# A change to a kernel

A Trainium2 kernel in raw Bass. Each change is traced through the code before it is run; then its result is given, and at the end why.

## The inputs

From the reference program:

~~~python
D_MODEL = 1024
BATCH = 1
SEQ = 512
DEPTH = 1
HEAD_DIM = 64
NA_HEADS = 8
NB_HEADS = 8
NB_KV_HEADS = 2
GRID_W = 64
NA_KH_MAX = 8
NA_KW = 16
WIN = 128
BLOCK = 128
ROPE_THETA = 10000.0
D_FF = 2816
EPS = 1e-6
WIDTH_A = NA_HEADS * HEAD_DIM
WIDTH_BQ = NB_HEADS * HEAD_DIM
WIDTH_BKV = NB_KV_HEADS * HEAD_DIM
D_IN = 3 * WIDTH_A + WIDTH_BQ + 2 * WIDTH_BKV + 2 * D_MODEL
SPLITS = (WIDTH_A, 2 * WIDTH_A, 3 * WIDTH_A,
          3 * WIDTH_A + WIDTH_BQ,
          3 * WIDTH_A + WIDTH_BQ + WIDTH_BKV,
          3 * WIDTH_A + WIDTH_BQ + 2 * WIDTH_BKV,
          3 * WIDTH_A + WIDTH_BQ + 2 * WIDTH_BKV + D_MODEL)
DEPTH_2 = 2
N_MIXERS = 2
CONV_K = 4
M_INNER = 2 * D_MODEL
M_HEADS = 4
M_DV = M_INNER // M_HEADS
M_DK = M_DV // 2
M_CHUNK = 64
R_WIDTH = 3 * D_MODEL // 2
R_BLOCKS = 8
R_BS = R_WIDTH // R_BLOCKS
LRU_C = 8.0
N_A = (DEPTH_2 + 1) // 2
N_B = DEPTH_2 // 2
_drawn_inputs = setup_inputs
def setup_inputs(seed=0):
    out = dict(first_inputs(seed))
    for name, value in second_inputs(seed + 1).items():
        if name != "x":
            out[name + "_2"] = value
    return out
def setup_inputs(seed=0):
    import zlib
    import numpy as np
    out = dict(_drawn_inputs(seed))
    spreads = {}
    factors = {'ffn1_norm': 3.975,
     'mix_norm': 8.0,
     'na_rpb': 5.038,
     'sink_logit': 8.0,
     'ffn2_norm': 4.755,
     'm_conv_b_2': 3.162,
     'm_b_i_2': 64.0,
     'm_skip_2': 3.59,
     'r_b_a_2': 55.734,
     'r_b_x_2': 29.102,
     'm_norm_w_2': 3.101}
    for name, (base, spread) in spreads.items():
        noise = np.random.default_rng([zlib.crc32(name.encode()), seed]).standard_normal(out[name].shape)
        drawn = base * np.exp(spread * noise) if base else spread * noise
        out[name] = __import__('jax').numpy.asarray(drawn.astype(out[name].dtype))
    for name, factor in factors.items():
        out[name] = (out[name] * factor).astype(out[name].dtype)
    return out
~~~

## The kernel

This version passes the check below. Parts that the changes do not touch are left out, as marked.

~~~python
import math
from contextlib import ExitStack, contextmanager
import concourse.bass as bass
from concourse import mybir
F32 = mybir.dt.float32
F32R = mybir.dt.float32r
ACT = mybir.ActivationFunctionType
ALU = mybir.AluOpType
AX_X = mybir.AxisListType.X
P = 128
T = 512
D = 1024
# ... lines 13 to 17 left out
EPS = 1e-6
# ... lines 19 to 22 left out
M_DK = 256
# ... lines 24 to 26 left out
F_PLAIN = 6
N_SP = 8
N_DOWN = 4
N_GR = N_SP + N_DOWN
U_FFN = 2 * F_PLAIN + DC
# ... lines 32 to 72 left out
HALF_LAST = (6, 7)
# ... lines 74 to 77 left out
V_FFN1, V_MIX, V_FFN2, V_FINAL, V_LN0, V_LN1, V_FINAL2 = (8 * k for k in range(7))
# ... lines 79 to 84 left out
V_ALL = V_PAIR + 4 * V_PER_PAIR
# ... lines 86 to 129 left out
class Lin:
    def __init__(self, c, m=0, i=None):
        self.c, self.m, self.i = c, m, i
    def __add__(self, k):
        return Lin(self.c + k, self.m, self.i)
    def v(self, scale=1):
        return self.c * scale if self.i is None else self.i * (self.m * scale) + self.c * scale
    def half(self):
        return Lin(self.c // 2, self.m // 2, self.i)
    @property
    def slot(self):
        assert self.m % 2 == 0
        return self.c % 2
class Steps:
    def __init__(self, engine, sem):
        self.engine, self.sem, self.at = engine, sem, Lin(0)
# ... lines 146 to 162 left out
SP_SEQ = sp_products()
N_PROD = len(SP_SEQ)
SP_AT = {kp: j for j, kp in enumerate(SP_SEQ)}
# ... lines 166 to 173 left out
def build_program(nc, x_in, w_in, mat_in, vec_in, bias_in, rope_in, maskb_in, ident_in, causal_in, out):
    ctx = ExitStack()
    with ctx:
        def sb(name, shape, dt=F32, scope=ctx):
            return scope.enter_context(nc.sbuf_tensor(name, shape, dt))
        def sem(name):
            return ctx.enter_context(nc.semaphore(name))
        vecs = sb("vecs", [P, V_ALL])
# ... lines 182 to 185 left out
        gg = sb("gg", [P, DC])
# ... lines 187 to 189 left out
        with ExitStack() as s:
            sq = sb("sq", [P, 2, T], F32, s)
        sums_r = sb("sums_r", [P, 2, T], F32R)
        sums_hi, sums_lo = sums_r[:, 0, :], sums_r[:, 1, :]
        sumsq = sb("sumsq", [P, T])
# ... lines 195 to 199 left out
        u_hi = sb("u_hi", [P, DC, T], F32R)
        u_lo = sb("u_lo", [P, DC, T], F32R)
        with ExitStack() as s:
# ... lines 203 to 213 left out
            with ExitStack() as s2:
# ... lines 215 to 218 left out
                with ExitStack() as s3:
                    uf = sb("uf", [P, DC, T], F32, s3)
                    with ExitStack() as s4:
# ... lines 222 to 225 left out
                        sqb = sb("sqb", [P, 2, T], F32, s4)
                        sumsqb = sb("sumsqb", [P, T], F32, s4)
# ... lines 228 to 332 left out
        lo_ready = sem("lo_ready")
        unit_used = sem("unit_used")
        half_used = sem("half_used")
# ... lines 336 to 341 stand in the diff
        rms_ready = sem("rms_ready")
        rstd_ready = sem("rstd_ready")
        u_hi_ready = sem("u_hi_ready")
# ... lines 345 to 362 left out
        xs_sum = sem("xs_sum")
# ... lines 364 to 468 left out
            return m2[:, :] if k == 2 else m4[:, :] if k == 4 else mx[:, p % 2, :]
        def quarter(t, kh, half):
            return t[:, 4 * kh:4 * kh + 4, half]
        def combo(t, k):
            return t[:, k, :].rearrange("p (k t) -> p k t", k=4)
        def hid_store(g):
            return hid_f[:, g, :]
        def hid_quarter(g, kh, half):
            at = 2048 * half + 1024 * kh
            return hid_store(g)[:, at:at + 1024].rearrange("p (k t) -> p k t", k=4)
        def hid_pair(p, half):
            return hid_store(p // 4).rearrange("p (h c k t) -> p h c k t", h=2, c=2, k=4)[:, half, :, p % 4, :]
        def spare(k):
            if k == T1:
                return sq[:, :, :].rearrange("p a t -> p (a t)").rearrange("p (k t) -> p k t", k=4)
            return quarter(blocks_f[:, 0 if k == T3 else 1, :, :], 0, H2)
        def x_block(p, row, half):
            c0 = 4 * ((p - N_SP) % 2) + 2 * row
# ... lines 487 to 489 left out
        def block_summed(f, g, order):
            return 4 * (3 * f + g + 1) + order
# ... lines 492 to 495 left out
        PER_F = F_PLAIN + 2 * N_SP
        QUARTERS = ((0, H1), (1, H1), (1, H2))
        T1, T2, T3, T4 = range(4)
# ... lines 499 to 542 left out
        def _(pe):
# ... lines 544 to 610 left out
            def norm_stat(q):
                if q == 0:
                    pe.wait_ge(sq_added, 9)
                    pe.wait_ge(consts, 5)
                    nc.tensor.matmul(stat[:, :], ones[:, :], sumsq[:, :], start=True, stop=True).then_inc(stat_ready, 1)
# ... lines 616 to 619 left out
            def pair_product(f, j):
# ... lines 621 to 623 left out
                pe.wait_ge(m_lo, N_PROD * f + j + 1)
                if j == 0:
                    pe.wait_ge(combo_lo, 21 * f + 7)
                if p in (N_SP, N_SP + 2):
                    pe.wait_ge(combo_lo, refilled(f, (p - N_SP) // 2, k))
# ... lines 629 to 950 left out
            def linear_chunk(k, *name):
                product(bank[linear_bank(*name)][:, :], [(k, u_hi[:, k, :], u_lo[:, k, :])], unit_of(*name), k == DC - 1,
# ... lines 953 to 960 left out
            linear_chunk(0, "X", 0, 0)
            pe.wait_ge(u_lo_ready, DC * 3 + DC)
# ... lines 963 to 969 stand in the diff
                            nc.tensor.matmul(bank[b][:, :], ones[:, :], sumsqb[:, :], start=True, stop=False)
                        nc.tensor.matmul(bank[b][:, :], ones_r[:, :], sums_hi, start=b == 4, stop=False)
# ... lines 972 to 1109 left out
            def last_stat(h):
                pe.wait_ge(tokens_summed, h + 1)
                for t, b in enumerate(STAT_LAST[h]):
                    nc.tensor.matmul(bank[b][:, 0:1], sumsq[:, (2 * h + t) * P:(2 * h + t + 1) * P], ones[:, 0:1], start=True, stop=False)
                pe.wait_ge(tokens_squared, 2 * h + 2)
                for t, b in enumerate(STAT_LAST[h]):
                    ins = nc.tensor.matmul(bank[b][:, 0:1], sq[:, 1, (2 * h + t) * P:(2 * h + t + 1) * P], ones[:, 0:1],
# ... lines 1117 to 1140 left out
        def _(act):
            act.dma_start(vecs[:, 0:DC], vec_in[:, 0:DC]).then_inc(gains_loaded, 16)
            load_x(act, 0)
            def split_raw(n):
                act.wait_ge(raw_loaded[n.slot], (n.half() + 1).v(16))
                if n.i is not None or n.c >= 2:
                    act.wait_ge(unit_used, (n + (-1)).v())
                nc.scalar.activation(w_hi[:, n.slot, :], w_raw[:, n.slot, :], ACT.Copy).then_inc(hi_ready, 1)
            def norm_chunk(q, m, nu, gcol):
                act.wait_ge(sq_added, m.v() + 9 * q if m.i is not None else 9 * q + m.c)
                if nu is not None:
                    col = vecs[:, bass.ds(m.v() + gcol, 1)] if m.i is not None else vecs[:, gcol + m.c:gcol + m.c + 1]
                    nc.scalar.activation(at_chunk(u_hi, m), at_chunk(x, m), ACT.Copy, scale=col).then_inc(u_hi_ready, 1)
                nc.scalar.activation(sq[:, m.slot:m.slot + 1, :], at_chunk(x, m), ACT.Square).then_inc(sq_ready, 1)
            def at_chunk(t, m):
                return t[:, bass.ds(m.v(), 1), :] if m.i is not None else t[:, m.c:m.c + 1, :]
            def sums_high(added):
                act.wait_ge(sq_added, added)
                nc.scalar.activation(sums_hi, sumsq[:, :], ACT.Copy).then_inc(sums_hi_ready, 1)
# ... lines 1160 to 1171 stand in the diff
                    nc.scalar.activation(gate_act[:, :], gate[:, :], ACT.Silu).then_inc(gate_acted, 1)
                def hid_high(i):
                    act.wait_ge(hid_ready, f * PER_F + i + 1)
                    nc.scalar.activation(hid_hi[:, i:i + 1, :], hid[:, :].unsqueeze(1), ACT.Copy).then_inc(hid_hi_ready, 1)
                if f > 0:
                    sums_high(27)
# ... lines 1178 to 1200 left out
                with act.Fori(3 if f == 0 else 1, F_PLAIN) as i:
# ... lines 1202 to 1207 left out
                    nc.scalar.activation(hid_hi[:, bass.ds(i, 1), :], hid[:, :].unsqueeze(1), ACT.Copy).then_inc(hid_hi_ready, 1)
                pairs_high(f, u0, q_next, nu_next, gcol)
            def pairs_high(f, u0, q_next, nu_next, gcol):
                down, u_next = u0 + 2 * F_PLAIN, u0 + U_FFN
                def mat_high(j):
                    k, p = SP_SEQ[j]
                    q = N_GR * f + p
                    if k in (1, 7):
                        act.wait_ge(m1_loaded[p % 2], 32 * (q // 2) + (16 if k == 1 else 32))
                    if k == 2:
                        act.wait_ge(m2_loaded, 16 * (q + 1))
                    if k == 4:
                        act.wait_ge(m4_loaded, 16 * (q + 1))
                    if k in (5, 6, 3):
                        act.wait_ge(mx_loaded[p % 2], 64 * (q // 2) + {5: 32, 6: 48, 3: 64}[k])
                    if j == 0:
                        act.wait_ge(combo_lo, 21 * f + 7)
                    if SP_SLOT_FREE[j] is not None:
                        act.wait_ge(m_used, N_PROD * f + SP_SLOT_FREE[j] + 1)
                    if j in (2, 3):
                        act.wait_ge(unit_used, down + DC - 3 + j)
                    nc.scalar.activation(slot_of(w_hi, w_hi2, j), product_source(k, p), ACT.Copy).then_inc(m_hi, 1)
                def combo_high(k, order):
                    act.wait_ge(xs_sum, block_summed(f, -1, order))
                    nc.scalar.activation(xs_hi[:, k, :], xs[:, k, :], ACT.Copy).then_inc(combo_hi, 1)
                def quarter_high(k):
# ... lines 1234 to 1236 left out
                    nc.scalar.activation(quarter(u_hi, kh, half), quarter(uf, kh, half), ACT.Copy).then_inc(combo_hi, 1)
                def ran(k, p):
                    act.wait_ge(m_used, N_PROD * f + SP_AT[k, p] + 1)
                def snap_p1(p):
# ... lines 1241 to 1243 left out
                    nc.scalar.activation(acc[:, p % 2, 0, :], bank[SP_BANKS[0][p % 2]][:, :], ACT.Copy).then_inc(snapped, 1)
                def snap_p6(p):
# ... lines 1246 to 1248 left out
                    nc.scalar.activation(acc[:, p % 2, 1, :], bank[SP_BANKS[0][p % 2]][:, :], ACT.Copy).then_inc(snapped, 1)
                def snap_p7(p):
# ... lines 1251 to 1253 left out
                    nc.scalar.activation(part3[:, p % 2, :], bank[SP_BANKS[0][p % 2]][:, :], ACT.Copy).then_inc(snapped, 1)
                def silu_first(p):
# ... lines 1256 to 1258 left out
                    nc.scalar.activation(ga1[:, :], bank[SP_BANKS[0][p % 2]][:, :], ACT.Silu, scale=-1.0).then_inc(gate_acted, 1)
                def silu_second(p):
                    act.wait_ge(c_ready, 3 * (N_SP * f + p) + 2)
                    nc.scalar.activation(part3[:, p % 2, :], part3[:, p % 2, :], ACT.Silu, scale=-1.0).then_inc(gate_acted, 1)
                def refill_high(k, g):
                    ran(k, N_SP - 1 + 2 * g)
                    if k <= 3:
                        kh, half = QUARTERS[k - 1]
                        act.wait_ge(hid_ready, hids(f, 4 * g + 3, 2))
                        ins = nc.scalar.activation(quarter(u_hi, kh, half), hid_quarter(g, kh, half == H2), ACT.Copy)
                    elif k == 4:
                        act.wait_ge(xs_sum, block_summed(f, g, 4))
# ... lines 1271 to 1277 stand in the diff
                    for k, p in (SP_SEQ[j - 5], SP_SEQ[j - 4]):
                        if p in (N_SP - 1, N_SP + 1) and (k == 4) == ((k, p) == SP_SEQ[j - 5]):
                            refill_high(k, (p - N_SP + 1) // 2)
                def square(m):
# ... lines 1282 to 1289 stand in the diff
                    act.wait_ge(x_added, reads(f, k, p))
# ... lines 1291 to 1296 stand in the diff
                        else:
                            two_squares(c)
                for m in range(DC - 2):
                    if m < 4:
                        combo_high((T1, T3, T2, T4)[m], m + 1)
# ... lines 1302 to 1304 left out
                for j in range(4):
                    mat_high(j)
                snap_p1(0)
                mat_high(4)
                mat_high(5)
                snap_p6(0)
                mat_high(6)
                mat_high(7)
                mat_high(8)
                snap_p7(0)
                snap_p1(1)
                mat_high(9)
                silu_second(0)
                mat_high(10)
                mat_high(11)
                silu_first(0)
                for p in range(1, N_SP):
                    at = SP_AT[1, p + 1]
                    mat_high(at)
                    snap_p6(p)
                    mat_high(at + 1)
                    refills(at + 1)
                    mat_high(at + 2)
                    refills(at + 2)
                    snap_p7(p)
                    mat_high(at + 3)
                    silu_second(p)
                    if p < N_SP - 1:
                        snap_p1(p + 1)
                    refills(at + 3)
                    mat_high(at + 4)
                    refills(at + 4)
                    mat_high(at + 5)
                    refills(at + 5)
                    silu_first(p)
                    mat_high(at + 6)
# ... lines 1341 to 1356 stand in the diff
                nc.scalar.activation(u_hi[:, m, :], x[:, m, :], ACT.Copy, scale=vecs[:, V_FFN1 + m:V_FFN1 + m + 1]).then_inc(u_hi_ready, 1)
            act.wait_ge(raw_loaded[0], 16)
            for half, ready in ((slice(0, 4 * P), first_hi), (slice(4 * P, 8 * P), hi_ready)):
                nc.scalar.activation(w_hi[:, 0, half], w_raw[:, 0, half], ACT.Copy).then_inc(ready, 1)
# ... lines 1361 to 1364 left out
            act.dma_start(vecs[:, DC:V_ALL], vec_in[:, DC:V_ALL]).then_inc(vec_loaded, 16)
            act.wait_ge(raw_loaded[1], 16)
            for half, ready in ((slice(0, 4 * P), first_hi), (slice(4 * P, 8 * P), hi_ready)):
                nc.scalar.activation(w_hi[:, 1, half], w_raw[:, 1, half], ACT.Copy).then_inc(ready, 1)
# ... lines 1369 to 1371 left out
            sums_high(18)
# ... lines 1373 to 1379 left out
            for t in range(4):
                nc.scalar.activation(v_a[:, t, :], bank[3 + t][:, :], ACT.Copy, scale=rstd_col[:, t:t + 1]).then_inc(va_ready, 1)
            for k in range(5):
# ... lines 1383 to 1386 left out
                for b in range(4):
                    s0, d0 = 32 * (b ^ 1), 32 * b
                    ins = nc.scalar.activation(swapped[d0:d0 + 32, k % 2, :], bank[Lin(G_MIX + 8 + k).slot][s0:s0 + 32, :], ACT.Copy)
                ins.then_inc(swapped_ready, 1)
            split_raw(Lin(U_MIX + 19))
            def attended_hi(q):
                act.wait_ge(attended, 4 * q + 4)
                y = ya_hi if q < 4 else yb_hi
                if q < 4:
                    dst = y[:, q, :].rearrange("p (r j c) -> p j r c", j=4, r=8)
                    nc.scalar.activation(dst, bank[3].rearrange("p (j r c) -> p j r c", j=4, r=8), ACT.Copy).then_inc(att_hi_ready, 1)
                else:
                    nc.scalar.activation(y[:, q - 4, :], bank[3][:, :], ACT.Copy).then_inc(att_hi_ready, 1)
            for t in range(N_PAIRS + 2):
                if t >= 6 and t % 4 == 2:
                    attended_hi(t // 4 - 1)
                if t >= 2:
# ... lines 1404 to 1412 left out
                    nc.scalar.activation(prob_t[:, s % 2, :, 0:nk], src, ACT.Copy).then_inc(prob_t_ready, 1)
                if t == 1:
                    act.wait_ge(vb_turned, 1)
                    nc.scalar.activation(v_b[:, :, :], bank[2].rearrange("p (t c) -> p t c", t=4), ACT.Copy).then_inc(vb_ready, 1)
# ... lines 1417 to 1434 left out
            for c in range(DC):
# ... lines 1436 to 1439 left out
                nc.scalar.activation(merged_hi[:, c, :], merged[:, c % 2, :], ACT.Copy).then_inc(merged_hi_ready, 1)
# ... lines 1441 to 1449 left out
            def x_hi(h, c):
# ... lines 1451 to 1453 left out
                nc.scalar.activation(xm_hi[:, c, :], xm[:, c % 2, 3:T + 3], ACT.Copy).then_inc(xm_hi_ready, 1)
            def x_silu(h, c):
# ... lines 1456 to 1458 left out
                nc.scalar.activation(xch[:, c, :], xc[:, h % 2, c, :], ACT.Copy).then_inc(xc_hi_ready, 1)
            def q_or_k(which, h):
                act.wait_ge(unit_used, unit_of(which, h).c + 1)
                end, dst, n, scale = (q_end, q_hi, T, M_DK ** -0.5) if which == "Q" else (k_end, k_hi, T - P, 1.0)
                for e in range(2):
                    b = bank[linear_bank(which, h, e)]
                    nc.scalar.activation(end[:, e, :], b[:, T - P:T], ACT.Copy, scale=scale)
                    nc.scalar.activation(dst[:, e, :], b[:, 0:n], ACT.Copy, scale=scale).then_inc(qk_hi_ready, 1)
# ... lines 1467 to 1485 left out
            def v_copies(h):
                act.wait_ge(unit_used, unit_of("V", h, 1).c + 1)
                for t in range(4):
                    dst = v_hi[:, t, :] if t < 3 else v_m[:, :]
                    nc.scalar.activation(dst, bank[V_BANKS[t]][:, :], ACT.Copy).then_inc(v_m_ready, 1)
            def weights_hi(h):
                act.wait_ge(s_ready, 4 * h + 4)
                for si in range(3):
                    act.wait_ge(sw_ready, 4 * h + si + 1)
                    part = slice(SW_AT[si], SW_AT[si + 1])
                    nc.scalar.activation(sw_hi[:, part], sw[:, part], ACT.Copy).then_inc(sw_hi_ready, 1)
            def den_square(h):
                act.wait_ge(den_ready, h + 1)
                nc.scalar.activation(den[:, :], bank[3][:, :], ACT.Square, scale=(4 * EPS) ** 0.5).then_inc(den_squared, 1)
            def hsum_high(h):
                act.wait_ge(h_summed, h + 1)
                nc.scalar.activation(hsum_hi, hsum[:, :], ACT.Copy).then_inc(hsum_hi_ready, 1)
            def variance_high(h):
                act.wait_ge(h_squared, 4 * h + 4)
                nc.scalar.activation(hsum_hi, hsum[:, :], ACT.Copy).then_inc(hsum_hi_ready, 1)
            def squares(h):
                for c in range(4):
# ... lines 1508 to 1510 left out
                    nc.scalar.activation(sq[:, c % 2, :], hh[:, c, :], ACT.Square).then_inc(h_sq_ready, 1)
            def head_rms(h):
                act.wait_ge(m_stat, 2 * h + 2)
                nc.scalar.activation(den[:, :], bank[3][:, :], ACT.Sqrt, scale=1.0 / M_DV).then_inc(m_rms, 1)
            def y_hi(h, c):
# ... lines 1516 to 1522 stand in the diff
            hi("X", 0, 2)
            hi("X", 0, 3)
            act.wait_ge(f_abs_ready, 1)
            nc.scalar.activation(g_rows[3][:, :], g_rows[2][:, :], ACT.Exp, scale=-1.0).then_inc(gates_act, 1)
# ... lines 1527 to 1550 left out
            nc.scalar.activation(rms[:, :], bank[4][:, :], ACT.Sqrt, bias=eps[:, 0:1], scale=1.0 / (EPS * D)).then_inc(rms_ready, 1)
# ... lines 1552 to 1666 left out
            def rc_hi_part(p, c):
                act.wait_ge(rconv_ready, 3 * p + c + 1)
                nc.scalar.activation(rc_hi[:, c, :], rc[:, c, :], ACT.Copy).then_inc(rc_hi_ready, 1)
            def r_gate(p):
                act.wait_ge(unit_used, U_PAIR0 + U_PAIR * p + 7)
                for c in range(3):
                    nc.scalar.activation(rgate[:, p % 2, c, :], bank[RR_BANKS[c]][:, :], ACT.Sigmoid,
                                         bias=vecs[:, V_PAIR + V_PER_PAIR * p + 15 + c:V_PAIR + V_PER_PAIR * p + 16 + c]).then_inc(rgates, 1)
            def i_gate(p):
# ... lines 1676 to 1678 left out
                for c in range(3):
                    nc.scalar.activation(igate[:, c, :], bank[RI_BANKS[c]][:, :], ACT.Sigmoid,
                                         bias=vecs[:, V_PAIR + V_PER_PAIR * p + 18 + c:V_PAIR + V_PER_PAIR * p + 19 + c]).then_inc(rgates, 1)
# ... lines 1682 to 1684 left out
            def decay_tanh(p, c):
                act.wait_ge(rgates, 6 * p + 3)
                nc.scalar.activation(decay[:, c, :], rgate[:, p % 2, c, :], ACT.Exp, scale=rate[:, 3, 3 * p + c:3 * p + c + 1]).then_inc(r_act, 1)
                if p > 0:
                    act.wait_ge(ry_lo_ready, 3 * (p - 1) + c + 1)
                nc.scalar.activation(tanh[:, c, :], rgate[:, p % 2, c, :], ACT.Tanh, scale=rate[:, 4, 3 * p + c:3 * p + c + 1]).then_inc(r_act, 1)
# ... lines 1691 to 1696 left out
            def ry_hi_part(p, c):
# ... lines 1698 to 1701 left out
                nc.scalar.activation(ry_hi[:, 3 * p + c, :], tanh[:, c, :], ACT.Copy).then_inc(ry_hi_ready, 1)
            for p in range(4):
                if p > 0:
                    r_hi(p, 1)
                    i_gate(p - 1)
                    if p > 1:
# ... lines 1708 to 1714 stand in the diff
                else:
                    for c in range(3):
                        g_silu(p - 1, c)
# ... lines 1718 to 1730 left out
                if p == 0:
                    act.wait_ge(rate_dve, 1)
                    nc.scalar.activation(rate[:, 1, :], rate[:, 0, :], ACT.Exp, scale=-1.0).then_inc(rate_act, 1)
# ... lines 1734 to 1763 left out
            for m in range(DC - 2):
# ... lines 1765 to 1767 left out
                if m in POOL_LAST:
                    act.wait_ge(sq_ready, DC * 6 + m + 1)
                    nc.scalar.activation(x[:, m, :], x[:, m, :], ACT.Copy, scale=vecs[:, V_FINAL2 + m:V_FINAL2 + m + 1])\
                      .then_inc(gain_ready, 1)
# ... lines 1772 to 1778 stand in the diff
                nc.scalar.activation(rms_col[:, 2 * h:2 * h + 2], sums, ACT.Sqrt, bias=eps[:, 0:1], scale=1.0 / D)\
                  .then_inc(rms_ready, 1)
            act.wait_ge(rcol_ready, 4)
            nc.scalar.activation(rstd[:, TOKENS[1]], bank[GAIN_LAST[2]][:, 0:T // 2], ACT.Copy).then_inc(rstd_copied, 1)
        @block.vector
        def _(dve):
            step = Steps(dve, vec_step)
            nc.vector.memset(ones[:, :], 1.0).then_inc(consts, 1)
            nc.vector.memset(eps[:, 0:1], EPS).then_inc(consts, 1)
            nc.vector.memset(eps[:, 1:2], EPS * EPS).then_inc(consts, 1)
# ... lines 1789 to 1792 left out
            def at_chunk(t, m):
                return t[:, bass.ds(m.v(), 1), :] if m.i is not None else t[:, m.c:m.c + 1, :]
            def split_lo(n):
                dve.wait_ge(hi_ready, (n + 1).v())
                nc.vector.tensor_tensor(w_lo[:, n.slot, :], w_raw[:, n.slot, :], w_hi[:, n.slot, :].bitcast(F32), ALU.subtract)\
                  .then_inc(lo_ready, 1)
# ... lines 1799 to 1802 left out
            def scaled(dst, g, b=None):
                return nc.vector.tensor_tensor(dst, bank[g.slot if b is None else b][:, :], rstd[:, :], ALU.mult)
            def u_lo_chunk(nu, m, gcol, g=None):
                dve.wait_ge(u_hi_ready, m.v() + 8 * nu + 1 if m.i is not None else 8 * nu + m.c + 1)
                g = vecs if g is None else g
                col = g[:, bass.ds(m.v() + gcol, 1)] if m.i is not None else g[:, gcol + m.c:gcol + m.c + 1]
                nc.vector.scalar_tensor_tensor(at_chunk(u_lo, m), at_chunk(x, m), col, at_chunk(u_hi, m).bitcast(F32),
                                               ALU.mult, ALU.subtract).then_inc(u_lo_ready, 1)
            def sums_low(k):
                dve.wait_ge(sums_hi_ready, k)
                lo_part(sums_lo, sumsq[:, :], sums_hi).then_inc(sums_lo_ready, 1)
# ... lines 1814 to 1817 left out
            def add_to_x(m, g, factor, b=None):
                nc.vector.scalar_tensor_tensor(at_chunk(x, m), bank[g.slot if b is None else b][:, :].unsqueeze(1), factor, at_chunk(x, m),
                                               ALU.mult, ALU.add).then_inc(bank_read, 1)
# ... lines 1821 to 1892 left out
            def combo_sum(k, f):
                b11, b12, b21, b22 = [quarter(uf, kh, half) for kh in range(2) for half in (H1, H2)]
                dve.wait_ge(uf_ready, DC * (f + 1))
                if k == T2:
                    dve.wait_ge(xs_sum, block_summed(f, -1, 1))
                if k == T4:
                    dve.wait_ge(xs_sum, block_summed(f, -1, 3))
                if k in (T1, T3):
                    left, right = {T1: (b11, b12), T3: (b22, b12)}[k]
                    nc.vector.tensor_tensor(combo(xs, k), left, right, ALU.subtract).then_inc(xs_sum, 1)
                else:
                    left, right = {T2: (combo(xs, T1), b22), T4: (combo(xs, T2), b21)}[k]
                    nc.vector.scalar_tensor_tensor(combo(xs, k), left, -1.0, right, ALU.mult, ALU.subtract).then_inc(xs_sum, 1)
            def pairs_low(f, u0, g0, nu_next, gcol, g_next):
                down, g_down, u_next = u0 + 2 * F_PLAIN, g0 + 2 * F_PLAIN, u0 + U_FFN
                def mat_low(j):
                    k, p = SP_SEQ[j]
                    dve.wait_ge(m_hi, N_PROD * f + j + 1)
# ... lines 1911 to 1914 left out
                def quarter_low(k):
                    kh, half = QUARTERS[k]
                    dve.wait_ge(combo_hi, 21 * f + (4, 6, 7)[k])
                    lo_part(quarter(u_lo, kh, half), quarter(uf, kh, half), quarter(u_hi, kh, half)).then_inc(combo_lo, 1)
                def ran(k, p):
                    dve.wait_ge(m_used, N_PROD * f + SP_AT[k, p] + 1)
                def up_first(p):
                    ran(2, p)
                    dve.wait_ge(snapped, 3 * (N_SP * f + p) + 1)
                    nc.vector.tensor_tensor(acc[:, p % 2, 0, :], bank[SP_BANKS[1][p % 2]][:, :], acc[:, p % 2, 0, :], ALU.add)\
                      .then_inc(c_ready, 1)
                def gate_second(p):
                    ran(5, p)
                    dve.wait_ge(snapped, 3 * (N_SP * f + p) + 3)
                    nc.vector.tensor_tensor(part3[:, p % 2, :], bank[SP_BANKS[2][p % 2]][:, :], part3[:, p % 2, :], ALU.add)\
                      .then_inc(c_ready, 1)
                def up_second(p):
                    ran(3, p)
                    dve.wait_ge(snapped, 3 * (N_SP * f + p) + 2)
                    nc.vector.tensor_tensor(acc[:, p % 2, 1, :], bank[SP_BANKS[2][p % 2]][:, :], acc[:, p % 2, 1, :], ALU.add)\
                      .then_inc(c_ready, 1)
                def hid_first(p):
                    dve.wait_ge(c_ready, 3 * (N_SP * f + p) + 1)
# ... lines 1938 to 1940 left out
                def hid_second(p):
                    dve.wait_ge(c_ready, 3 * (N_SP * f + p) + 3)
# ... lines 1943 to 1945 left out
                def block_sum(t, g):
                    b11, b12, b21, b22 = [hid_quarter(g, kh, half) for kh in range(2) for half in range(2)]
                    dve.wait_ge(hid_ready, hids(f, 4 * g + 3, 2))
                    if t in (T1, T3):
                        if g > 0:
                            dve.wait_ge(combo_lo, refilled(f, g - 1, {T1: 5, T3: 7}[t]))
                        ins = nc.vector.tensor_tensor(spare(t), b11 if t == T1 else b22, b12, ALU.subtract)
                    elif t == T2:
                        dve.wait_ge(xs_sum, block_summed(f, g, 1))
# ... lines 1955 to 1961 stand in the diff
                    dve.wait_ge(combo_hi, refilled(f, g, k))
                    if k <= 3:
                        kh, half = QUARTERS[k - 1]
                        ins = lo_part(quarter(u_lo, kh, half), hid_quarter(g, kh, half == H2), quarter(u_hi, kh, half))
                    elif k == 4:
                        ins = lo_part(xs_lo[:, T4, :], xs[:, T4, :], xs_hi[:, T4, :])
                    else:
                        t = {5: T1, 6: T2, 7: T3}[k]
                        ins = lo_part(combo(xs_lo, t), spare(t), combo(xs_hi, t))
                    ins.then_inc(combo_lo, 1)
                def refills(j):
                    for k, p in (SP_SEQ[j - 5], SP_SEQ[j - 4]):
                        if p in (N_SP - 1, N_SP + 1) and (k == 4) == ((k, p) == SP_SEQ[j - 5]):
                            refill_low(k, (p - N_SP + 1) // 2)
                def block4(j):
                    k, p = SP_SEQ[j]
                    if k == 4 and p in (N_SP - 1, N_SP + 1):
                        block_sum(T4, (p - N_SP + 1) // 2)
                def x_read(j):
                    k, p = SP_SEQ[j]
                    if p >= N_SP:
                        ran(k, p)
                        row, half, factor = {1: (0, H1, 0.5), 2: (0, H1, 0.5), 6: (0, H2, 0.5), 3: (0, H2, 0.5),
                                             7: (1, H2, -0.5), 5: (1, H2, -0.5), 4: (1, H1, -0.5)}[k]
                        o = bank[SP_BANKS[{2: 1, 5: 2, 3: 2}.get(k, 0)][p % 2]]
# ... lines 1987 to 1992 stand in the diff
                for m in range(DC):
                    if m < 2:
                        combo_sum((T2, T4)[m], f)
                    if 1 <= m < 5:
                        combo_low((T1, T3, T2, T4)[m - 1], m)
                    if 3 <= m < 6:
                        quarter_low(m - 3)
                    if m < DC - 2:
                        split_lo(Lin(down + 2 + m))
# ... lines 2002 to 2015 left out
                for p in range(1, N_SP):
                    at = SP_AT[1, p + 1]
# ... lines 2018 to 2024 left out
                    if p == 5:
                        block_sum(T1, 0)
                    mat_low(at + 3)
# ... lines 2028 to 2034 stand in the diff
                    mat_low(at + 5)
# ... lines 2036 to 2042 stand in the diff
                    hid_second(p)
                for j in range(SP_AT[1, N_SP + 1], SP_AT[2, N_GR - 1] + 2):
# ... lines 2045 to 2074 stand in the diff
                    step.wait()
                    ins = nc.vector.scalar_tensor_tensor(dst, src[:, c, j:j + T], w(j), dst, ALU.mult, ALU.add)
                    if j < 3:
# ... lines 2078 to 2086 left out
            for m in range(DC):
                u_lo_chunk(0, Lin(m), V_FFN1)
            halves_lo(1)
            dve.wait_ge(vec_loaded, 16)
            nc.vector.tensor_tensor(gg[:, :], vecs[:, V_FINAL:V_FINAL + DC], vecs[:, V_LN0:V_LN0 + DC], ALU.mult).then_inc(gg_ready, 1)
            ffn(0, 0, 1, V_MIX, U_FFN1, G_FFN1)
            for m in range(4):
# ... lines 2094 to 2096 left out
                split_lo(n + 2)
# ... lines 2098 to 2101 left out
                nc.vector.tensor_tensor(qk_a[:, m, :].rearrange("p (j r c) -> p j r c", j=4, r=8),
                                        bank[HELD_BANKS[m] if m < 2 else g.slot][:, :].rearrange(by_window, j=4, r=8),
# ... lines 2104 to 2116 left out
            for k in range(5):
# ... lines 2118 to 2120 left out
                nc.vector.tensor_tensor(qk_b[:, k, :], bank[g.slot][:, :], rope[:, 0, :], ALU.mult).then_inc(bank_read, 1)
# ... lines 2122 to 2126 left out
                nc.vector.tensor_tensor(qk_b[:, k, :], qk_b[:, k, :], rot_sin[:, :], ALU.add).then_inc(rotated, 1)
# ... lines 2128 to 2192 left out
            for c in range(DC):
# ... lines 2194 to 2202 left out
                nc.vector.tensor_tensor(merged[:, c % 2, :], branch[:, 0, :], branch[:, 1, :], ALU.add).then_inc(merged_ready, 1)
# ... lines 2204 to 2230 left out
            def x_conv(h, c):
                dve.wait_ge(bank_read, evicted("X", h, c))
                col = V_HEAD + V_PER_HEAD * h
                convolve(xc[:, h % 2, c, :], xm, lambda j: vecs[:, col + 4 * c + j:col + 4 * c + j + 1],
                         vecs[:, col + 16 + c:col + 17 + c], c % 2).then_inc(conv_ready, 1)
# ... lines 2236 to 2251 left out
            def q_or_k_lo(which, h):
                top, dst, n, scale = (q_hi, q_lo, T, M_DK ** -0.5) if which == "Q" else (k_hi, k_lo, T - P, 1.0)
# ... lines 2254 to 2372 left out
            nc.vector.tensor_scalar(cum_f[:, :], e_row[:, :], math.log(4 * EPS), -70.0, ALU.add, ALU.max).then_inc(gates_dve, 1)
# ... lines 2374 to 2666 left out
            for k in range(DC - 1, 2 * DC - 2):
# ... lines 2668 to 2672 left out
                if k == DC - 1:
                    for m in HALF_LAST:
                        unit_done(Lin(U_ROUT + m))
                        nc.vector.scalar_tensor_tensor(x[:, m, :], bank[ROUT_BANKS[m]][:, :], 1.0, x[:, m, :], ALU.mult, ALU.add)                          .then_inc(part_added, 1)
            def add_tokens(m, h):
                dve.wait_ge(tokens_done, 2 * h + m - HALF_LAST[0] + 1)
                nc.vector.scalar_tensor_tensor(x[:, m, TOKENS[h]], bank[TOKEN_BANKS[h][m - HALF_LAST[0]]][:, TOKENS[h]], 1.0, x[:, m, TOKENS[h]],
                                               ALU.mult, ALU.add).then_inc(tokens_added, 1)
# ... lines 2681 to 2683 left out
            def last_scaled(m, h):
# ... lines 2685 to 2687 left out
                else:
                    nc.vector.scalar_tensor_tensor(xt, xt, vecs[:, V_FINAL2 + m:V_FINAL2 + m + 1], gain, ALU.mult, ALU.mult)\
# ... lines 2690 to 2708 left out
        def _(pool):
            step = Steps(pool, pool_step)
            def norm_sum(q, chunks=DC):
                if q > 0:
                    pool.wait_ge(stat_ready, q)
# ... lines 2714 to 2720 stand in the diff
                    pool.dma_start(dst, mat_in[4 * (N_GR * f + p) + k]).then_inc(sem, 16)
                def add(dst, p, k, sem):
                    pool.dma_start(dst, mat_in[4 * (N_GR * f + p) + k], accum_op=ALU.add).then_inc(sem, 16)
                def split(k, p):
                    pool.wait_ge(m_lo, N_PROD * f + SP_AT[k, p] + 1)
# ... lines 2726 to 2733 left out
                def s1(p):
                    pool.wait_ge(mx_loaded[p % 2], 64 * ((N_GR * f + p) // 2) + 16)
                    add(mx[:, p % 2, :], p, 3, mx_loaded[p % 2])
                def s2(p):
                    split(5, p)
                    add(mx[:, p % 2, :], p, 0, mx_loaded[p % 2])
                def s3(p):
                    split(1, p)
                    add(m1[:, p % 2, :], p, 2, m1_loaded[p % 2])
                def s4(p):
                    split(6, p)
                    add(mx[:, p % 2, :], p, 1, mx_loaded[p % 2])
# ... lines 2746 to 2807 left out
            norm_sum(2)
            pool.wait_ge(unit_used, U_FFN2)
            load_matrices(1)
# ... lines 2811 to 2822 stand in the diff
                pool.dma_start(nm[:, h % 2, :], gate_rows[h:h + 1, :].to_broadcast([P, T])).then_inc(nm_loaded, 16)
            def load_floor(h):
                pool.dma_start(fl[:, :], gate_rows[4 + h:5 + h, :].to_broadcast([P, T])).then_inc(fl_loaded, 16)
            def mask(h):
                pool.wait_ge(nm_loaded, 16 * (h + 1))
                nc.gpsimd.tensor_tensor(nmask[:, :].rearrange("p (s t) -> p s t", s=4), nm[:, h % 2, :].rearrange("p (s t) -> p s t", s=4),
                                        causal[:, :].unsqueeze(1).to_broadcast([P, 4, P]), ALU.add).then_inc(nmask_ready, 1)
# ... lines 2830 to 2839 left out
            for h in range(M_HEADS):
# ... lines 2841 to 2847 left out
                step(nc.gpsimd.tensor_tensor(hsum[:, :], hh[:, 0, :], hh[:, 1, :], ALU.add))
                pool.wait_ge(h_ready, 4 * h + 3)
                step.wait()
                step(nc.gpsimd.tensor_tensor(hsum[:, :], hsum[:, :], hh[:, 2, :], ALU.add))
                pool.wait_ge(h_ready, 4 * h + 4)
                step.wait()
                nc.gpsimd.tensor_tensor(hsum[:, :], hsum[:, :], hh[:, 3, :], ALU.add).then_inc(h_summed, 1)
# ... lines 2855 to 2861 left out
                for c in range(4):
# ... lines 2863 to 2865 left out
                    nc.gpsimd.tensor_tensor(hsum[:, :], den[:, :] if c == 0 else hsum[:, :], sq[:, c % 2, :], ALU.add)\
# ... lines 2867 to 2878 left out
                        pool.wait_ge(g_ready, 3 * p + c + 1)
                        pool.wait_ge(h_scanned, 3 * p + c + 1)
                        nc.gpsimd.tensor_tensor(tanh[:, c, :], rgate[:, p % 2, c, :], g_act[:, c, :], ALU.mult).then_inc(ry_ready, 1)
# ... lines 2882 to 2888 stand in the diff
            for m in POOL_LAST:
                nc.gpsimd.tensor_tensor(x[:, m, TOKENS[1]], x[:, m, TOKENS[1]], rstd[:, TOKENS[1]], ALU.mult).then_inc(pool_out, 1)
def blocks(w, pairs):
    import numpy as np
    u = np.zeros((P, UB * P), np.float32)
    for k, (r, c) in enumerate(pairs):
# ... lines 2895 to 2915 left out
    for part in range(4):
# ... lines 2917 to 2958 left out
    for part in range(2):
# ... lines 2960 to 2993 left out
        col, part = V_HEAD + h * V_PER_HEAD, slice(h * M_DV, (h + 1) * M_DV)
# ... lines 2995 to 3001 left out
        col, part = V_PAIR + p * V_PER_PAIR, slice(p * 3 * P, (p + 1) * 3 * P)
# ... lines 3003 to 3052 left out
~~~

## The check

Each version is built for the chip and then run in the instruction-level simulator with its race detector on. The run must end, and the outputs must be finite and agree with the reference within bounds. A version can fail by a data race, a semaphore race, a deadlock, NaN or inf, wrong values, a read of memory that it has not written, or a refusal by the build. The simulator fills memory that was never written with NaN and refuses most reads of bytes that still belong to an earlier tile. The race detector takes semaphore waits and drains, with what follows from them, as order. Queue order serves between TensorE's matmuls and transposes, except in the row-tile case below; on another engine it does not order a compute instruction's write after an earlier compute instruction's read, whatever the distance. It also counts as data races, when nothing orders them, two engines on one PSUM bank and 32-partition quadrant, reads included; two matmuls from different row tiles of one tiling mode into one bank and quadrant; and two Pool instructions in which different Q7 cores both read or both write the same 16 partitions, the cores being counted from each operand's start partition. A wait on an engine's compute instruction covers its earlier compute instructions. Most reads of SBUF or PSUM bytes last written under another tensor's name are refused, padding included.

## Change 1, to the kernel above

~~~diff
--- before.py
+++ after.py
@@ -336,6 +336,7 @@
         bank_read = sem("bank_read")
         sq_ready = sem("sq_ready")
         sq_added = sem("sq_added")
+        sqb_added = sem("sqb_added")
         sums_hi_ready = sem("sums_hi_ready")
         sums_lo_ready = sem("sums_lo_ready")
         stat_ready = sem("stat_ready")
@@ -963,7 +964,7 @@
             linear_chunk(DC - 1, "G")
             for k in range(1, DC):
                 if k == 6:
-                    pe.wait_ge(sq_added, 45)
+                    pe.wait_ge(sqb_added, 7)
                     pe.wait_ge(sums_lo_ready, 3)
                     for b in (3, 4):
                         if b == 3:
@@ -1160,12 +1161,6 @@
             def norm_rms(q):
                 act.wait_ge(stat_ready, q + 1)
                 nc.scalar.activation(rms[:, :], stat[:, :], ACT.Sqrt, bias=eps[:, 0:1], scale=1.0 / D).then_inc(rms_ready, 1)
-            def double_chunk(m):
-                act.wait_ge(sq_added, 27 + m.v(2))
-                nc.scalar.activation(at_chunk(u_hi, m), at_chunk(x, m), ACT.Copy, scale=gg[:, bass.ds(m.v(), 1)]).then_inc(u_hi_ready, 1)
-                nc.scalar.activation(sq[:, m.slot:m.slot + 1, :], at_chunk(x, m), ACT.Square, scale=EPS ** 0.5).then_inc(sq_ready, 1)
-                nc.scalar.activation(sqb[:, m.slot:m.slot + 1, :], at_chunk(x, m), ACT.Square,
-                                     scale=vecs[:, bass.ds(m.v() + V_FINAL, 1)]).then_inc(sq_ready, 1)
             def ffn(f, q, q_next, nu_next, gcol, u0, g0):
                 def gate_silu(i):
                     act.wait_ge(bank_read, g0 + 2 * i + 3)
@@ -1271,7 +1266,7 @@
                         ins = nc.scalar.activation(xs_hi[:, T4, :], xs[:, T4, :], ACT.Copy)
                     else:
                         t = {5: T1, 6: T2, 7: T3}[k]
-                        act.wait_ge(xs_sum, block_summed(f, g, {T1: 1, T3: 2, T2: 3}[t]))
+                        act.wait_ge(xs_sum, block_summed(f, g, {T1: 1, T2: 2, T3: 3}[t]))
                         ins = nc.scalar.activation(combo(xs_hi, t), spare(t), ACT.Copy)
                     ins.then_inc(combo_hi, 1)
                 def refills(j):
@@ -1282,8 +1277,10 @@
                     act.wait_ge(sq_added, 9 * q_next + m)
                     nc.scalar.activation(sq[:, m % 2, :], x[:, m, :], ACT.Square).then_inc(sq_ready, 1)
                 def two_squares(m):
-                    act.wait_ge(sq_added, 27 + 2 * m)
+                    act.wait_ge(sq_added, 27 + m)
                     nc.scalar.activation(sq[:, m % 2, :], x[:, m, :], ACT.Square, scale=EPS ** 0.5).then_inc(sq_ready, 1)
+                    if m >= 2:
+                        act.wait_ge(sqb_added, max(1, m - 2))
                     nc.scalar.activation(sqb[:, m % 2, :], x[:, m, :], ACT.Square,
                                          scale=vecs[:, V_FINAL + m:V_FINAL + m + 1]).then_inc(sq_ready, 1)
                 def two_chunks(m, k, p):
@@ -1291,6 +1288,7 @@
                     for c in (m, m + 1):
                         g = vecs[:, gcol + c:gcol + c + 1] if f == 0 else gg[:, c:c + 1]
                         nc.scalar.activation(u_hi[:, c, :], x[:, c, :], ACT.Copy, scale=g).then_inc(u_hi_ready, 1)
+                def squares_of_two(m):
                     for c in (m, m + 1):
                         if f == 0:
                             square(c)
@@ -1341,16 +1339,20 @@
                 for j in range(SP_AT[1, N_SP + 1], SP_AT[2, N_GR - 1] + 2):
                     mat_high(j)
                     refills(j)
-                mat_high(N_PROD - 2)
                 act.wait_ge(m_used, N_PROD * f + SP_LAST_IN[0] + 1)
                 split_raw(Lin(u_next))
                 two_chunks(0, 3, N_GR - 2)
+                mat_high(N_PROD - 2)
+                squares_of_two(0)
                 mat_high(N_PROD - 1)
                 two_chunks(2, 3, N_GR - 2)
+                squares_of_two(2)
                 act.wait_ge(m_used, N_PROD * f + SP_LAST_IN[1] + 1)
                 split_raw(Lin(u_next + 1))
                 two_chunks(4, 3, N_GR - 1)
+                squares_of_two(4)
                 two_chunks(6, 4, N_GR - 1)
+                squares_of_two(6)
             def start_high(m):
                 if m < 2 or m % 2 == 0:
                     act.wait_ge(x_loaded[m if m < 2 else m // 2 + 1], 16)
@@ -1516,7 +1518,7 @@
                 act.wait_ge(y_ready, 4 * h + c + 1)
                 dst = yh if h < M_HEADS - 1 else xch
                 nc.scalar.activation(dst[:, c, :], hh[:, c, :], ACT.Copy).then_inc(y_hi_ready, 1)
-            sums_high(45)
+            sums_high(36)
             hi("X", 0, 1)
             act.wait_ge(stat_ready, 4)
             nc.scalar.activation(rms[:, :], bank[3][:, :], ACT.Sqrt, bias=eps[:, 1:2], scale=1.0 / D).then_inc(rms_ready, 1)
@@ -1708,7 +1710,7 @@
                         for c in range(3):
                             ry_hi_part(p - 2, c)
                 if p == 0:
-                    sums_high(54)
+                    sums_high(45)
                 r_hi(p, 2)
                 if p == 0:
                     norm_rms(5)
@@ -1772,7 +1774,7 @@
             for h in range(2):
                 for k, m in enumerate(HALF_LAST):
                     act.wait_ge(tokens_added, 2 * h + k + 1)
-                    act.wait_ge(sq_added, 9 * 6 + m)
+                    act.wait_ge(sq_added, 9 * 5 + m)
                     nc.scalar.activation(sq[:, k, TOKENS[h]], x[:, m, TOKENS[h]], ACT.Square).then_inc(tokens_squared, 1)
                 act.wait_ge(stat_ready, 7 + h)
                 sums = banks[:, STAT_LAST[h][0]:STAT_LAST[h][1] + 1, 0:1].rearrange("p a b -> p (a b)")
@@ -1955,7 +1957,7 @@
                         ins = nc.vector.scalar_tensor_tensor(spare(T2), spare(T1), -1.0, b22, ALU.mult, ALU.subtract)
                     else:
                         ran(4, N_SP - 1 + 2 * g)
-                        dve.wait_ge(xs_sum, block_summed(f, g, 3))
+                        dve.wait_ge(xs_sum, block_summed(f, g, 2))
                         ins = nc.vector.scalar_tensor_tensor(combo(xs, T4), spare(T2), -1.0, b21, ALU.mult, ALU.subtract)
                     ins.then_inc(xs_sum, 1)
                 def refill_low(k, g):
@@ -1987,6 +1989,14 @@
                         dst = x_block(p, row, half)
                         nc.vector.scalar_tensor_tensor(dst, o[:, :].rearrange("p (c t) -> p c t", c=2), factor, dst,
                                                        ALU.mult, ALU.add).then_inc(x_added, 1)
+                def two_low(m):
+                    for c in (m, m + 1):
+                        u_lo_chunk(nu_next, Lin(c), gcol, g_next)
+                def second_sums(m):
+                    for c in (m, m + 1):
+                        dve.wait_ge(sq_ready, 24 + 2 * c + 2)
+                        dve.wait_ge(sqb_added, c - 1)
+                        nc.vector.tensor_tensor(sumsqb[:, :], sumsqb[:, :], sqb[:, c % 2, :], ALU.add).then_inc(sqb_added, 1)
                 def down_add(m):
                     unit_done(Lin(down + m))
                     add_to_x(Lin(m), Lin(g_down + m), 0.5)
@@ -2028,7 +2038,7 @@
                     x_read(at)
                     refills(at + 3)
                     if p == 5:
-                        block_sum(T3, 0)
+                        block_sum(T2, 0)
                     mat_low(at + 4)
                     x_read(at + 1)
                     refills(at + 4)
@@ -2036,7 +2046,7 @@
                     refills(at + 5)
                     hid_first(p)
                     if p == 5:
-                        block_sum(T2, 0)
+                        block_sum(T3, 0)
                     mat_low(at + 6)
                     block4(at + 2)
                     up_second(p)
@@ -2045,30 +2055,34 @@
                     mat_low(j)
                     x_read(j - 3)
                     block4(j - 4)
+                    if j == SP_AT[2, N_SP + 1]:
+                        block_sum(T1, 1)
+                    if j == SP_AT[1, N_SP + 2]:
+                        block_sum(T2, 1)
+                    if j == SP_AT[4, N_SP + 1]:
+                        block_sum(T3, 1)
                     refills(j)
-                    if j == SP_AT[6, N_SP + 1]:
-                        block_sum(T1, 1)
-                    if j == SP_AT[2, N_SP + 1]:
-                        block_sum(T3, 1)
-                    if j == SP_AT[7, N_SP + 1]:
-                        block_sum(T2, 1)
+                split_lo(Lin(u_next))
+                x_read(N_PROD - 5)
                 mat_low(N_PROD - 2)
-                x_read(N_PROD - 5)
-                split_lo(Lin(u_next))
-                for m in range(2):
-                    u_lo_chunk(nu_next, Lin(m), gcol, g_next)
+                two_low(0)
+                x_read(N_PROD - 4)
                 mat_low(N_PROD - 1)
-                x_read(N_PROD - 4)
-                for m in range(2, 4):
-                    u_lo_chunk(nu_next, Lin(m), gcol, g_next)
+                if f == 1:
+                    dve.wait_ge(sq_ready, 28)
+                    nc.vector.tensor_tensor(sumsqb[:, :], sqb[:, 0, :], sqb[:, 1, :], ALU.add).then_inc(sqb_added, 1)
                 x_read(N_PROD - 3)
+                two_low(2)
                 x_read(N_PROD - 2)
                 split_lo(Lin(u_next + 1))
-                for m in range(4, 6):
-                    u_lo_chunk(nu_next, Lin(m), gcol, g_next)
+                if f == 1:
+                    second_sums(2)
+                two_low(4)
                 x_read(N_PROD - 1)
-                for m in range(6, 8):
-                    u_lo_chunk(nu_next, Lin(m), gcol, g_next)
+                two_low(6)
+                if f == 1:
+                    second_sums(4)
+                    second_sums(6)
             def convolve(dst, src, w, b, c):
                 step(nc.vector.tensor_scalar(dst, src[:, c, 0:T], w(0), b, ALU.mult, ALU.add))
                 for j in range(1, 4):
@@ -2714,7 +2728,7 @@
                 nc.gpsimd.memset(sumsq[:, :], 0.0).then_inc(sq_added, 1)
                 for m in range(chunks):
                     pool.wait_ge(sq_ready, DC * q + m + 1)
-                    pool.wait_ge(sq_added, 9 * q + m + 1)
+                    pool.wait_ge(sq_added, 9 * (q if q < 4 else q - 1) + m + 1)
                     nc.gpsimd.tensor_tensor(sumsq[:, :], sumsq[:, :], sq[:, m % 2, :], ALU.add).then_inc(sq_added, 1)
             def load_matrices(f):
                 def load(dst, p, k, sem):
@@ -2811,12 +2825,10 @@
             pool.wait_ge(stat_ready, 3)
             pool.wait_ge(hid_ready, hids(1, N_SP - 1, 1))
             nc.gpsimd.memset(sumsq[:, :], 0.0).then_inc(sq_added, 1)
-            nc.gpsimd.memset(sumsqb[:, :], 0.0).then_inc(sq_added, 1)
             for m in range(DC):
-                for k, (total, part) in enumerate(((sumsq, sq), (sumsqb, sqb))):
-                    pool.wait_ge(sq_ready, 24 + 2 * m + k + 1)
-                    pool.wait_ge(sq_added, 27 + 2 + 2 * m + k)
-                    nc.gpsimd.tensor_tensor(total[:, :], total[:, :], part[:, m % 2, :], ALU.add).then_inc(sq_added, 1)
+                pool.wait_ge(sq_ready, 24 + 2 * m + 1)
+                pool.wait_ge(sq_added, 27 + 1 + m)
+                nc.gpsimd.tensor_tensor(sumsq[:, :], sumsq[:, :], sq[:, m % 2, :], ALU.add).then_inc(sq_added, 1)
             pool.wait_ge(stat_ready, 5)
             pool.dma_start(causal[:, :], causal_in).then_inc(causal_loaded, 16)
             def load_neg_max(h):
@@ -2882,7 +2894,7 @@
             norm_sum(6, HALF_LAST[0])
             for h in range(2):
                 pool.wait_ge(tokens_squared, 2 * h + 1)
-                pool.wait_ge(sq_added, 9 * 6 + 1 + HALF_LAST[0])
+                pool.wait_ge(sq_added, 9 * 5 + 1 + HALF_LAST[0])
                 nc.gpsimd.tensor_tensor(sumsq[:, TOKENS[h]], sumsq[:, TOKENS[h]], sq[:, 0, TOKENS[h]], ALU.add).then_inc(tokens_summed, 1)
             pool.wait_ge(gain_ready, len(POOL_LAST))
             pool.wait_ge(rstd_copied, 1)
~~~

### Trace

1. The diff, hunk by hunk.
 - New semaphore `sqb_added`. PE waits `sqb_added` 7 in place of `sq_added` 45.
 - `double_chunk` is removed from ACT.
 - `refill_high` and T4 of `block_sum` renumber their `xs_sum` waits to the order T1, T2, T3, T4.
 - `two_squares` waits 27 + m on `sq_added` and, for m >= 2, waits on `sqb_added`. `squares_of_two` is split out of `two_chunks`, and the ACT tail is reordered.
 - `sums_high(45)` becomes 36 and `sums_high(54)` becomes 45. The ACT token squares wait 9 * 5 + m.
 - On DVE, `two_low` and `second_sums` are new, `block_sum` calls move, the tail is reordered, and DVE now writes `sumsqb` from `sqb`.
 - On Pool, `norm_sum` waits 9 * (q if q < 4 else q - 1) + m + 1. The `sumsqb` memset and its adds go. The token sums wait 9 * 5 + 1 + HALF_LAST[0].

2. `xs_sum` order. `block_summed` gives 4 * (3f + g + 1) + order. For g = 0, DVE now issues T1 (p == 5), then T2, then T3, later T4, so the counts are 1, 2, 3, 4. ACT waits {T1: 1, T2: 2, T3: 3}. T2 reads `spare(T1)` after count 1, and T4 reads `spare(T2)` after count 2. These values match.

3. Does T2 of g = 1 overwrite `spare(T2)` before its g = 0 readers finish? After the `hid_ready` wait that all share, T1 and T3 wait on `combo_lo`; T2 waits only on `xs_sum`. T3's wait used to stand before T2. T2 is now issued at j == SP_AT[1, N_SP + 2]. PE waits `refilled(f, 0, k)` before product (k, N_SP), and DVE's `x_read` runs `ran(k, p)` for products through j - 3. If (6, N_SP) lies there, its completion covers the reads of that spare by `refill_high` on ACT and `refill_low` on DVE. The body of `sp_products` is left out, so the exact position is not printed. Nothing printed shows a failure here.

4. `sqb` and `sumsqb`. The first DVE add waits `sq_ready` 28, that is 24 + 4, both squares of chunks 0 and 1, and writes the whole of `sumsqb`, so no memset is needed. It leaves `sqb_added` at 1. `second_sums` for c = 2 waits `sq_ready` 30 and `sqb_added` 1, leaving 2; c = 5 waits 36 and 4; c = 7 waits 40 and 6, leaving 7. PE waits 7. ACT at m = 2 and 3 waits 1; at m = 4 it waits 2, the add that read slot 0 at c = 2; at m = 7 it waits 5, the add of c = 5. The buffers are ordered, and both operands are F32 in SBUF.

5. Can the f = 1 tail lock? DVE issues `x_read(N_PROD - 5)` before `mat_low(N_PROD - 2)`, and ACT's `two_chunks(0, 3, N_GR - 2)` stands before `mat_high(N_PROD - 2)`. DVE's wait for 28 follows `mat_low(N_PROD - 1)`, whose ACT half is issued after `squares_of_two(0)`. `second_sums(2)` stands after `x_read(N_PROD - 2)`; ACT's squares of chunks 2 and 3 need no later DVE read, as `two_chunks(2, ...)` names the same (3, N_GR - 2). `second_sums(4)` and `second_sums(6)` come after all reads. No cycle shows.

6. `sq` in the double norm. Pool's memset takes `sq_added` from 27 to 28, and add m takes it to 29 + m, ending at 36. ACT at m = 2 waits 29, after add 0; at m = 7 it waits 34, after add 5. `sums_high(36)` is the end of this group. Correct.

7. The later norms. Before the change the double group ended at 27 + 18 = 45, so q = 5 ran 45 to 54 and q = 6 began at 54. Now the double group ends at 36, q = 5 runs 36 to 45, and q = 6 begins at 45. `norm_sum(5)` waits 36 + m + 1, `sums_high(45)` fits, and `norm_sum(6, HALF_LAST[0])` waits 45 + m + 1 and ends at 45 + 1 + 6 = 52. The token sums wait 52. After that `tokens_summed` is incremented, not `sq_added`, so 52 is the last value of q = 6.

8. Who waits for `sq` to be free in those norms? Pool reads `sq[:, m % 2, :]`, and the only signal of that read is `.then_inc(sq_added, 1)`; no other Pool instruction stands inside the loop. The writer of chunk m >= 2 must therefore wait, directly or through another engine, for the add of chunk m - 2. In the passing kernel that count is 9 * q + m: for q = 6 and m = 2, 54 + 1 + 1 = 56. For q = 5 and m = 2 it is 47.

9. Was that writer's wait changed? The printed helper is `act.wait_ge(sq_added, m.v() + 9 * q if m.i is not None else 9 * q + m.c)` in `norm_chunk`, with a `nu is not None` branch that lets a square be made without a `u_hi` write. The diff does not touch it. The calls for q = 5 and q = 6 are in left-out lines (among them 1765 to 1767 of the `for m in range(DC - 2)` loop), and left-out lines are unchanged. The only late square whose wait is changed is the `HALF_LAST` one, 9 * 6 + m to 9 * 5 + m. Does another printed line rebase the others? `norm_sum` is rebased on the Pool side only, and no definition shared with ACT changes.

10. The wait run by hand. At q = 5, Pool's memset brings `sq_added` to 37 and then waits `sq_ready` 41. Any sufficient old wait for square m = 2 is at least 47, while at most two adds can precede it: 37 + 2 = 39. With `norm_chunk(5, ...)`, square 0 itself would wait 45 against 37. ACT waits for Pool's adds, and Pool waits for ACT's squares. If q = 5 were somehow spared, q = 6 asks at least 56 for its third square, and 52 is the highest value ever reached. The waiting engine never proceeds, and the output stores never follow.

11. Could the old order have come from something other than `sq_added`? `stat_ready` and `sums_hi_ready` follow only whole sums, and PE and DVE do not see single Pool adds. The Trainium skill's page on hangs lists an unsatisfiable set of semaphore waits as a usual cause, which is this shape.

12. Forecast. The FFN reordering and the new `sqb` chain hold in the printed lines; the `spare(T2)` rewrite of step 3 is only a possible race. The renumbering of `sq_added` lowers the counts of the last two norms by 9, while the squares that wait on the old counts keep them. That stall is met on every schedule, so the run is expected to stop in a deadlock at the second layer's norm. The remaining uncertainty is that the call lines are not printed.

Verdict before the run: it deadlocks (chance of passing: 8 in 100).

### Result

The version deadlocked.

~~~text
DeadlockException: Deadlock detected!
simulate(): machine quiescent with 19 timeline(s) still parked — deadlock:
  core 0 I-13033: parked on SemWait { wait: SyncWait { sync_type: semaphore, id: 121, ant_name: Some("sq_added"), wait_mode: sem_ge_imm, wait_value: Some(45), wait_reg: None }, receive_overhead_ns: 8 }
  core 0 I-16245: parked on SemWait { wait: SyncWait { sync_type: semaphore, id: 128, ant_name: Some("u_hi_ready"), wait_mode: sem_ge_imm, wait_value: Some(33), wait_reg: None }, receive_overhead_ns: 7 }
[cut]
~~~

## Trying a fix

Steps 9 and 10 found it. In the cut message, I-13033 wants `sq_added` 45, likely `norm_chunk(5, ...)` at chunk 0; I-16245 wants `u_hi_ready` 33, its copy with `nu` 4. The helper needs the base `norm_sum` received; mended there, all its callers follow.

~~~diff
--- before.py
+++ after.py
@@ -1149,5 +1149,6 @@
                 nc.scalar.activation(w_hi[:, n.slot, :], w_raw[:, n.slot, :], ACT.Copy).then_inc(hi_ready, 1)
             def norm_chunk(q, m, nu, gcol):
-                act.wait_ge(sq_added, m.v() + 9 * q if m.i is not None else 9 * q + m.c)
+                base = 9 * (q if q < 4 else q - 1)
+                act.wait_ge(sq_added, m.v() + base if m.i is not None else base + m.c)
                 if nu is not None:
                     col = vecs[:, bass.ds(m.v() + gcol, 1)] if m.i is not None else vecs[:, gcol + m.c:gcol + m.c + 1]
~~~

With the patch, `norm_chunk` asks 36 + m at q = 5 and 45 + m at q = 6, so square m >= 2 again waits for add m - 2; earlier norms keep their counts. The stall came after both FFNs, which favours their new order. The remaining risk is a left-out wait on an old `sq_added` count, above all in the final norm's loop, which likely calls this helper. Chance of passing: 85 in 100.

The patched version passed the check.

The run confirms that no wait still asks for a `sq_added` count that is not reached, left-out ones included; the patched version was not run on a chip. The patch cures the fault and gives up no part of the change: each square from chunk 2 on again waits for the add two chunks earlier. The try took from left-out lines that `norm_chunk` is called at q = 5 and in the last loop, and said likely both times.

## Why change 1 failed

The rule comes from the code: a `wait_ge` passes only if its count is reached. `sq_added` is never reset between norms in the printed lines, so each later wait carries the sum of all earlier increments. Before the change, both engines used 9 * q, and the double norm's eighteen increments filled the two places q = 3 and q = 4. A chip would hang as well: the Trainium skill's page on debugging hangs lists unsatisfiable semaphore waits as a cause.

The trace in hindsight. The forecast was right. Steps 8 to 10 decided it, and they hold. Steps 9 and 10 rested on left-out `norm_chunk` calls; the parked waits and the passing run after a patch of that helper alone support them. Step 3's doubt about `spare(T2)` stayed open because `sp_products` is left out. The patched version keeps the change's `block_sum` order, and its run drew no race report, which settles that doubt for the checker. The same pass supports steps 4 to 6.

To carry over. When a change removes increments from a semaphore that is counted cumulatively over many phases, recompute every later wait on it on every engine, including helpers that the diff does not touch.
